# A change to a kernel

A Trainium2 kernel in raw Bass. Each change is traced through the code before it is run; then its result is given, and at the end why.

## The inputs

From the reference program:

~~~python
D_MODEL = 1024
BATCH = 1
SEQ = 256
DEPTH = 2
GRID_W = 64
CTX_LEN = 256
D_MIX = 1024
HEAD_DIM = 64
EPS = 1e-6
A_GROUPS = 4
A_WIDTH = A_GROUPS * HEAD_DIM
CHUNK = 128
B_HEADS = 8
B_KV_HEADS = 2
B_GROUP = B_HEADS // B_KV_HEADS
B_WIDTH = B_HEADS * HEAD_DIM
B_KV_WIDTH = B_KV_HEADS * HEAD_DIM
Q_BLOCK = 128
ATTN_SCALE = HEAD_DIM ** -0.5
ROPE_THETA = 10000.0
HALF_ROT = HEAD_DIM // 2
ROPE_FREQS = HALF_ROT // 2
C_HEADS = 4
C_WIDTH = C_HEADS * HEAD_DIM
M_CHUNK = 128
F_BIAS_LO = 3.0
F_BIAS_HI = 6.0
SPLIT_SIZES = (A_WIDTH, A_WIDTH, A_WIDTH,
               B_WIDTH, B_KV_WIDTH, B_KV_WIDTH, B_WIDTH,
               C_WIDTH, C_WIDTH, C_WIDTH, C_WIDTH, C_WIDTH, 4 * C_HEADS)
D_IN = 3 * A_WIDTH + 2 * B_WIDTH + 2 * B_KV_WIDTH + 5 * C_WIDTH + 4 * C_HEADS
N_MIXERS = 4
N_HEADS = D_MODEL // HEAD_DIM
RMS_EPS = 1e-6
NEG_INF = -1e30
ATTN_QBLOCK = 128
MOBA_BLOCK = 256
MOBA_TOPK = 3
MOBA_QCHUNK = 32
MLA_HEADS = N_HEADS
MLA_Q_LORA = 3 * D_MODEL // 8
def setup_inputs(seed=0):
    out = dict(first_inputs(seed))
    for name, value in second_inputs(seed + 1).items():
        if name != "x":
            out[name + "_2"] = value
    return out
def setup_inputs(seed=0):
    import zlib
    import numpy as np
    out = dict(_drawn_inputs(seed))
    spreads = {}
    factors = {'b_ada': 4.994,
     'g_norm': 6.622,
     'b_s': 8.0,
     'g_q': 8.0,
     'g_k': 8.0,
     'g_head': 8.0,
     'norm_mix_2': 5.507,
     'norm_final_2': 2.846,
     'b_q_norm_2': 8.0,
     'b_kv_norm_2': 8.0,
     'ffn_conv_b_2': 3.706}
    for name, (base, spread) in spreads.items():
        noise = np.random.default_rng([zlib.crc32(name.encode()), seed]).standard_normal(out[name].shape)
        drawn = base * np.exp(spread * noise) if base else spread * noise
        out[name] = jnp.asarray(drawn.astype(out[name].dtype))
    for name, factor in factors.items():
        out[name] = (out[name] * factor).astype(out[name].dtype)
    return out
~~~

## The kernel

This version passes the check below. Parts that the changes do not touch are left out, as marked.

~~~python
from contextlib import ExitStack
import numpy as np
import concourse.bass as bass
from concourse import mybir
F32 = mybir.dt.float32
F32R = mybir.dt.float32r
ALU = mybir.AluOpType
ACT = mybir.ActivationFunctionType
AXX = mybir.AxisListType.X
P = 128
D = 1024
KD = D // P
SEQ, CTX = 256, 256
T = SEQ + CTX
TT = T // P
# ... lines 16 to 31 left out
    at = 0
# ... lines 33 to 41 left out
    at = 0
# ... lines 43 to 50 left out
IDENT_AT = 320
FIRST_AT = IDENT_AT + P
def shape_constants():
# ... lines 54 to 62 left out
    row = np.arange(P)
    gate_row, max_row = row % 64 < 16, (row % 64 >= 32) & (row % 64 < 48)
    used = (gate_row | max_row)[:, None]
# ... lines 66 to 91 left out
ADA, IN, OUT, QKV, WO_A, LAT, UQ, UKV, WO_B, FFN_ORDER = 12, 13, 4, 12, 4, 3, 3, 2, 4, 33
# ... lines 93 to 101 left out
IN_NAMES = ("head0", "head1", "ck", "bq0", "bq1", "cq", "au", "av", "az", "bz0", "bz1", "cz", "co")
# ... lines 103 to 109 left out
class Signals:
# ... lines 111 to 119 left out
    def raises(self, key, by=1):
        sem = self.sem(key[0])
        self.value[key[0]] += by
        assert key not in self.reached, key
        self.reached[key] = self.value[key[0]]
        return sem, by
    def when(self, key):
        return self.sem(key[0]), 1 if self.known is None else self.known[key]
    def due(self, eng, *keys):
        points = []
        for key in keys:
            while not isinstance(key, list) and key in self.alias:
                key = self.alias[key]
            if isinstance(key, list):
                points += self.due(eng, *key)
            elif key is not None:
                sem, value = self.when(key)
                who = (str(eng.engine), key[0])
                if self.seen.get(who, 0) < value:
                    self.seen[who] = value
                    points.append((sem, value))
        return points
class Use:
    def __init__(self, mem, name, n, fill, free, before):
        self.mem, self.empty = mem, before
        kind = name.rstrip("0123456789")
        self.full = (f"{kind}_filled_by_{fill}", name, n)
        self.read = {who: (f"{kind}_read_by_{who}", name, n) for who in free}
# ... lines 148 to 150 left out
        self.name, self.mem, self.n, self.before = name, mem, 0, []
    def take(self, fill, free):
        u = Use(self.mem, self.name, self.n, fill, free, self.before)
        self.n += 1
        self.before = u.freed
        return u
# ... lines 157 to 159 left out
    def take(self, fill, free=("dve",)):
        self.n += 1
        return self.buffers[(self.n - 1) % len(self.buffers)].take(fill, free)
# ... lines 163 to 170 left out
def program(nc, known, stream, first, con, gate_b, b_s, w_s, last_gain, out):
    with ExitStack() as ctx:
        sg = Signals(nc, ctx, known)
        raises, when, due, alias = sg.raises, sg.when, sg.due, sg.alias
# ... lines 175 to 177 left out
        FIRST = sb("FIRST", [P, FIRST_AT + KD * T])
        X = FIRST[:, FIRST_AT:].rearrange("p (k t) -> p k t", t=T)
# ... lines 180 to 192 left out
        KDUP = sb("KDUP", [P, 2, T])
# ... lines 194 to 197 left out
        BS = sb("BS", [P, 2, 2, P])
        WST = sb("WST", [P, 4, P])
        MOD = sb("MOD", [P, 2, 24, 2])
        SINGLES = sb("SINGLES", [P, 16])
        EPST, MROW, MSUM = SINGLES[:, 0:1], SINGLES[:, 1:2], SINGLES[:, 8:16]
        GAIN = sb("GAIN", [P, 2, 2, KD])
        COND = sb("COND", [P, 2 * KD + 30])
# ... lines 205 to 207 left out
        STAT = sb("STAT", [P, 8, 2, 4])
# ... lines 209 to 222 left out
        def vec(name, k=0, n=1):
            return V[:, VEC[name] + k:VEC[name] + k + n]
# ... lines 225 to 228 left out
        def spread(ap, n, to):
            return ap.unsqueeze(2).broadcast_to([ap.shape[0], n, to])
# ... lines 231 to 233 left out
        ident = FIRST[:, IDENT_AT:FIRST_AT]
        QB, KB, CQ, CK, AU, AZ, BZ, CZ, CO = 0, 4, 5, 7, 9, 11, 13, 17, 19
# ... lines 236 to 243 left out
        BESIDE = ring_of(banks[2:8])
# ... lines 245 to 255 left out
        def take(n, split=True, at=None):
            got = []
            for j in range(n):
                c = Chunk()
                c.i = len(chunks)
                if at is None:
                    r = len(in_ring) % RAW
                    c.raw = raw[r]
                    c.loaded = (f"raw{r}_loaded", c.i)
                    c.before = in_ring[-RAW] if len(in_ring) >= RAW else None
                    in_ring.append(c)
                else:
                    c.raw = at[j]
                    c.loaded = (f"borrowed{c.i}_loaded", c.i)
                    c.before = None
                c.used = None
                c.n = CHUNK
                c.split = split
                if split:
                    c.s = len(split_list)
                    c.w = (whi[c.s % SPLIT], wlo[c.s % SPLIT])
                    c.hi = [("weight_hi_made", c.s, h) for h in range(2)]
                    c.lo = [("weight_lo_made", c.s, h) for h in range(2)]
                    split_list.append(c)
                chunks.append(c)
                got.append(c)
            return got
        done = {"hi": 0, "lo": 0}
        def split_hi(act, upto):
            while done["hi"] < min(2 * upto, 2 * len(split_list)):
                c, h = split_list[done["hi"] // 2], done["hi"] % 2
                for point in due(act, c.loaded):
                    act.wait_ge(*point)
                if c.s >= SPLIT:
                    for point in due(act, split_list[c.s - SPLIT].used):
                        act.wait_ge(*point)
                part = slice(h * c.n // 2, (h + 1) * c.n // 2)
                nc.scalar.activation(c.w[0][:, part], c.raw[:, part], ACT.Copy).then_inc(*raises(c.hi[h]))
                done["hi"] += 1
        def split_lo(dve, upto):
            while done["lo"] < min(2 * upto, 2 * len(split_list)):
                c, h = split_list[done["lo"] // 2], done["lo"] % 2
                for point in due(dve, c.loaded):
                    dve.wait_ge(*point)
                if c.s >= SPLIT:
                    for point in due(dve, split_list[c.s - SPLIT].used):
                        dve.wait_ge(*point)
                part = slice(h * c.n // 2, (h + 1) * c.n // 2)
                for point in due(dve, c.hi[h]):
                    dve.wait_ge(*point)
                nc.vector.tensor_tensor(c.w[1][:, part], c.raw[:, part], c.w[0][:, part].bitcast(F32),
                                        ALU.subtract).then_inc(*raises(c.lo[h]))
                done["lo"] += 1
# ... lines 309 to 312 left out
        def keep_clock(e, bank, n, *after):
            for point in due(e, ("ones_set",), *after):
                e.wait_ge(*point)
            for _ in range(n):
                mm = nc.tensor.matmul(bank[:, 0:P], ONES[:], ONES[:], start=True, stop=True, skip_group_check=True)
            return mm
        def tick(who):
            return raises((f"{who}_step", sg.value.get(f"{who}_step", 0) + 1))
        def ticked(who):
            return sg.sem(f"{who}_step"), sg.value[f"{who}_step"]
# ... lines 323 to 326 left out
        LN_EXP = "natural_log_exp_and_others"
        class AdaPair:
# ... lines 329 to 332 left out
            def take(self, ring, copied_by="dve"):
                self.row, self.turned = ring.take("pe", (copied_by,)), ring.take("pe", ("dve",))
            def multiply(self, e, n):
                c, row = self.cs[n], self.row
                for point in due(e, ("cond_made",), ("cond_padded",), c.loaded, row.empty):
                    e.wait_ge(*point)
                for k in range(KD):
                    j = k % 4
                    mm = nc.tensor.matmul(row.mem[32 * j:32 * j + 32, 256 * n:256 * (n + 1)],
                                          COND[:, 2 * k:2 * k + 32], c.raw[:, k * 256:(k + 1) * 256], start=(k < 4),
                                          stop=(k >= 4))
                mm.then_inc(*raises(c.used))
            def copy_rows(self, e, who="dve"):
                for point in due(e, self.cs[0].used, self.cs[1].used):
                    e.wait_ge(*point)
                copy_out(who, self.room, self.row.mem[:]).then_inc(*raises(self.row.read[who]))
            def turn(self, e):
                for point in due(e, self.row.freed, self.turned.empty, ("x0_loaded", 0)):
                    e.wait_ge(*point)
                for j, src in enumerate((2, 3, 0, 1) if self.i < 4 else range(4)):
                    mm = nc.tensor.transpose(self.turned.mem[:, P * j:P * (j + 1)], self.room[:, P * src:P * (src + 1)],
                                             ident)
                mm.then_inc(*raises(self.turned.full))
            def add_bias(self, e):
                l, i, u = self.l, self.i, self.turned
                for point in due(e, u.full, ("x0_loaded", 0)):
                    e.wait_ge(*point)
                nc.vector.tensor_reduce(
                    MSUM[:].rearrange("p (j v) -> p j v", v=2),
                    u.mem[:].rearrange("p (j g r) -> p j r g", g=4, r=32)[:, :, 0:2, :],
                    AXX, ALU.add).then_inc(*raises(u.read["dve"]))
                for point in due(e, u.freed):
                    e.wait_ge(*point)
                if i < 4:
                    bias = vec("b_ada", 24 * l, 24).rearrange("p (h j) -> p h j", h=3)[:, 0:2, 2 * i:2 * i + 2]
                    made = MOD[:, l].rearrange("p (h j) v -> p h j v", h=3)[:, 0:2, 2 * i:2 * i + 2, :]
                    x = MSUM[:].rearrange("p (h j v) -> p h j v", h=2, v=2)
                    bias = bias.unsqueeze(3).broadcast_to([P, 2, 2, 2])
                else:
                    at = 16 + 4 * (i - 4)
                    made, x = MOD[:, l, at:at + 4], MSUM[:].rearrange("p (j v) -> p j v", v=2)
                    bias = spread(vec("b_ada", 24 * l + at, 4), 4, 2)
                nc.vector.tensor_tensor(made, x, bias, ALU.add).then_inc(*raises(("shift_made", l, i)))
                if i < 4:
                    for point in due(e, ("shift_made", l, i)):
                        e.wait_ge(*point)
                    nc.vector.scalar_tensor_tensor(
                        GAIN[:, l, :, 2 * i:2 * i + 2].rearrange("p v k -> p k v"),
                        MOD[:, l, KD + 2 * i:KD + 2 * i + 2, :], 1.0, spread(vec("g_norm", KD * l + 2 * i, 2), 2, 2),
# ... lines 382 to 387 stand in the diff
                self.after = after
            def take_step(self, n):
                if n % 2 == 0 and n // 2 < len(self.pairs):
                    self.pairs[n // 2].take(self.ring)
            def split_first(self, e, who):
                pass
            def pe_step(self, e, n):
                if n % 2 == 0 and n > 0:
                    self.pairs[n // 2 - 1].turn(e)
                if n < 2 * len(self.pairs):
                    self.pairs[n // 2].multiply(e, n % 2)
            def step(self, e, who, n):
                if who == "dve":
                    if n % 2 == 0 and n > 0:
                        self.pairs[n // 2 - 1].add_bias(e)
                    if n % 2:
                        self.pairs[n // 2].copy_rows(e)
                split = split_hi if who == "act" else split_lo
                if n == self.steps - 2:
                    split(e, self.after.s + 0.5)
        def start(pairs):
# ... lines 409 to 412 left out
            sq[-1].freed[:] = [tot.full]
            ri = tile.take("act", ("dve",))
            others = ring_of([b for b in tile.buffers if b.mem is not ri.mem])
            tmp = [others.take("dve", ("act", "dve")) for _ in range(KD)]
# ... lines 417 to 422 stand in the diff
                nc.tensor.matmul(tot.mem[:], ONES[:], sq[k].mem[:], start=k == 1, stop=k == KD - 1).then_inc(
                    *raises(sq[k].read["pe"] if k < KD - 1 else tot.full))
            def pe(e):
                first = s.first
                by_token, keys = first.jobs[0:TT], first.jobs[TT]
# ... lines 428 to 443 stand in the diff
                pairs[1].turn(e)
                for j in (*by_token[2:], keys):
                    first.fill_part(e, j, (1,))
                pairs[2].multiply(e, 0)
                pairs[2].multiply(e, 1)
                for j in by_token[0:3]:
                    first.fill_part(e, j, (2,))
                pairs[2].turn(e)
                for j in (by_token[3], keys):
                    first.fill_part(e, j, (2,))
                for j in (*by_token, keys):
                    first.fill_part(e, j, (3,))
                pairs[3].multiply(e, 0)
                pairs[3].multiply(e, 1)
                for j in by_token[0:2]:
                    first.fill_part(e, j, (4,))
                pairs[3].turn(e)
                for j in (*by_token[2:], keys):
                    first.fill_part(e, j, (4,))
# ... lines 463 to 480 stand in the diff
                        nc.vector.scalar_tensor_tensor(tmp[k].mem[:, q], X[:, k, q], GAIN[:, 0, v, k:k + 1],
                                                       ri.mem[:, q], ALU.mult, ALU.mult).then_inc(
# ... lines 483 to 515 stand in the diff
                split_hi(e, 1.5)
                pairs[2].copy_rows(e, "act")
                split_hi(e, 2)
                act_operand(e, 2)
                pairs[3].copy_rows(e, "act")
                act_operand(e, 3)
                split_hi(e, 3)
            def dve(e):
                nc.vector.memset(ONES[:], 1.0).then_inc(*raises(("ones_set",)))
                nc.vector.memset(EPST[:], EPS).then_inc(*raises(("eps_set",)))
                nc.vector.memset(COND[:, 16:], 0.0).then_inc(*raises(("cond_padded",)))
                nc.vector.memset(VA[:], 1.0).then_inc(*raises(("va_ones_set",)))
                nc.vector.memset(STATE[:], 0.0).then_inc(*raises(("state_zeroed",)))
                nc.vector.memset(ROWMAX[:], 0.0).then_inc(*raises(("row_maxima_zeroed",)))
                for k in range(1, KD, 2):
                    for point in due(e, sq[k - 1].full, sq[k].full):
# ... lines 532 to 547 stand in the diff
                pairs[1].add_bias(e)
                dve_scale(e, 1)
                dve_operand(e, 1)
                split_lo(e, 1.5)
                pairs[2].add_bias(e)
                dve_scale(e, 2)
                dve_operand(e, 2)
                split_lo(e, 2)
                pairs[3].add_bias(e)
                dve_scale(e, 3)
                dve_operand(e, 3)
# ... lines 559 to 564 stand in the diff
                self.l, self.wo, self.gain_ready = l, wo, gain_ready
                self.last = wo.jobs[-1]
                wo.until, wo.after_act = len(wo.jobs) - 1, self.square
                self.sq = [tile.take("act", ("pool" if 0 < k < KD - 2 else "pe",)) for k in range(KD)]
                self.tot = [ABANK.take("pe", ("act",)) for _ in range(2)]
                self.ri = tile.take("act", ("dve",))
                others = ring_of([b for b in tile.buffers if b.mem is not self.ri.mem])
                self.tmp = [others.take("dve", ("act", "dve")) for _ in range(KD)]
# ... lines 573 to 575 left out
                self.ri.freed[:] = [self.tmp[-1].full]
                self.half = [slice(SEQ * v, SEQ * v + SEQ) for v in range(2)]
                self.squared = lambda k, v: ("last_squared", l, k, v) if k >= KD - 2 else self.sq[k].full
                self.block_half = lambda k: [("norm_hi_made", l, k, 0), ("norm_lo_made", l, k, 0)]
# ... lines 580 to 608 left out
            def root(self, e, v):
# ... lines 610 to 612 left out
                nc.scalar.activation(x[:, q], u.mem[:, 0:SEQ], ACT.Ln, bias=EPST[:, 0:1], scale=1.0 / D).then_inc(
# ... lines 614 to 616 left out
                nc.scalar.activation(x[:, q], x[:, q], ACT.Exp, scale=-0.5).then_inc(*raises(("norm_root", self.l, v)))
            def upper(self, e, k, v):
# ... lines 619 to 621 left out
                nc.scalar.activation(OPH[:, k, q], self.tmp[k].mem[:, q], ACT.Identity,
                                     bias=MOD[:, self.l, k, v:v + 1]).then_inc(*raises(("norm_hi_made", self.l, k, v)))
# ... lines 624 to 647 left out
            def scale(self, e, k, v):
                q, u = self.half[v], self.tmp[k]
                if k == KD - 1:
                    room = self.block_half(0) if v == 0 else self.block(0)
                else:
                    room = [self.sq[k + 1].read["pool"] if k + 1 < KD - 2 else self.summed[v]]
# ... lines 654 to 676 left out
        class SquareSum:
# ... lines 678 to 683 left out
            def square(self, e, k):
                for point in due(e, self.sq[k].empty):
                    e.wait_ge(*point)
                nc.scalar.activation(self.sq[k].mem[:, 0:SEQ], self.src(k), ACT.Square).then_inc(*raises(self.sq[k].full))
# ... lines 688 to 734 left out
        def inverse_root(e, name, out, src, scale, ready, read):
            for point in due(e, ready, ("eps_set",)):
                e.wait_ge(*point)
            bias = EPST[:, 0:1] if scale is not None else 0.0
# ... lines 739 to 742 left out
            nc.scalar.activation(out, out, ACT.Exp, scale=-0.5).then_inc(*raises(("factor_made", name)))
        def scaled_operand(name, src, nk, gain, ready, op_free, lo, dst=0, summed=None, gain_ready=None, given_by=None):
# ... lines 745 to 805 left out
        def product(name, jobs, op_block, bank=None):
# ... lines 807 to 841 left out
            def fill_part(e, j, ks):
# ... lines 843 to 849 left out
                if j.frees_head and ks[-1] == 3:
                    mm.then_inc(*raises(j.head[0].used))
# ... lines 852 to 908 left out
        def tm_parts(c, lo, n, tts, at=0, first_token=0):
            return [(c, lambda m, i=i: m[:, at + i * n:at + (i + 1) * n], KD,
                     lambda k, tt=tt: (op(k, first_token + tt * P, P), cols(c, k, lo, n))) for i, tt in enumerate(tts)]
        def fill(who, e, t, ins_out, ins_in, u):
            for point in due(e, t.empty):
                e.wait_ge(*point)
            copy_out(who, ins_out, ins_in).then_inc(*raises(t.full))
        def copy_out(who, ins_out, ins_in, func=ACT.Copy, scale=1.0):
            if who == "act":
                return nc.scalar.activation(ins_out, ins_in, func, scale=scale)
            return nc.vector.tensor_copy(ins_out, ins_in)
        def projections(l, op_block, chunks_in):
            n = T if l == 0 else SEQ
            cs = dict(zip(IN_NAMES, chunks_in))
            s = Piece()
            def to(at, who, func=ACT.Copy, tokens=n):
                def evict(e, u, t, view):
                    dst = proj(at, 2)[:, :, 0:tokens] if t is None else proj(at + t)[:, 0, :]
                    copy_out(who, dst, view, func).then_inc(*raises(u.read[who]))
# ... lines 928 to 1009 left out
        class HeadNorms:
# ... lines 1011 to 1025 left out
            def scale(self, b):
# ... lines 1027 to 1033 left out
                def act(e):
# ... lines 1035 to 1041 left out
                    nc.scalar.activation(t.mem[:, 0:m], t.mem[:, 0:m], ACT.Exp, scale=-0.5).then_inc(
# ... lines 1043 to 1050 left out
            def rotate_keys(self):
                l, st, t = self.l, stage(f"k{self.l}_rotate"), self.t["k"]
                plain = [BESIDE.take("pe", ("dve",)) for _ in range(2)]
                turned = [BESIDE.take("pe", ("dve",)) for _ in range(2)]
                self.k_ready = t.freed
                def pe(e):
# ... lines 1057 to 1061 left out
                    for kv in range(2):
                        for point in due(e, ("head_scaled", l, "k"), plain[kv].empty, turned[kv].empty):
                            e.wait_ge(*point)
                        twice(turned[kv].mem[:, 0:SEQ], con_("rot16"), kv, kn[:, 0:SEQ]).then_inc(*raises(turned[kv].full))
                        twice(plain[kv].mem[:], ident, kv, kn).then_inc(*raises(plain[kv].full))
                def dve(e):
                    for kv in range(2):
# ... lines 1069 to 1071 left out
                        nc.vector.tensor_tensor(tv, turned[kv].mem[:, 0:SEQ], con_("sin1"), ALU.mult).then_inc(
# ... lines 1073 to 1075 left out
                        nc.vector.tensor_copy(KDUP[:, kv, SEQ:T], plain[kv].mem[:, SEQ:T]).then_inc(*tick("dve"))
# ... lines 1077 to 1083 left out
            def rotate(self, b):
                l, (at, m, g, ready), st, t = self.l, self.blocks[b], stage(f"q{self.l}_rotate"), self.t[b]
                turned = self.ring.take("pe", ("dve",))
                x = proj(at)[:, 0, 0:SEQ]
                self.q_ready[b] = t.freed
                def pe(e):
                    for point in due(e, ("head_scaled", l, b), turned.empty):
                        e.wait_ge(*point)
                    nc.tensor.matmul(turned.mem[:, 0:SEQ], con_("rot16"), x, start=True, stop=True).then_inc(
                        *raises(turned.full))
                def dve(e):
                    for point in due(e, turned.full):
                        e.wait_ge(*point)
                    nc.vector.tensor_tensor(t.mem[:, 0:SEQ], turned.mem[:, 0:SEQ], con_("sin1"), ALU.mult).then_inc(
                        *raises(turned.read["dve"]))
                    nc.vector.tensor_tensor(x, x, con_("cos1"), ALU.mult).then_inc(*tick("dve"))
                    for point in due(e, turned.freed):
                        e.wait_ge(*point)
                    e.wait_ge(*ticked("dve"))
# ... lines 1103 to 1106 left out
        class CausalPairs:
# ... lines 1108 to 1196 left out
            def act_step(self, e, what, p):
                if what == "exp":
                    for b, (at, n) in enumerate(((0, P), (P, SEQ))):
                        for r in range(2):
# ... lines 1201 to 1203 left out
                            nc.scalar.activation(self.E[p][r].mem[:, at:at + n], self.S[p][r].mem[:, at:at + n], ACT.Exp,
                                                 bias=STAT[:, p, 0, i:i + 1], accum_out=STAT[:, p, 1, i:i + 1]).then_inc(
# ... lines 1206 to 1229 left out
        class HeadPairs:
# ... lines 1231 to 1261 left out
            def turn(self, e, j):
                p, c0, kb0, nkb = self.blocks[j]
                for r in range(2):
                    for point in due(e, ("p_normed", self.name, j, r), self.T[j][r].empty):
                        e.wait_ge(*point)
                    for b in range(nkb):
                        mm = nc.tensor.transpose(self.T[j][r].mem[:, b * P:(b + 1) * P],
                                                 self.E[j][r].mem[:, b * P:(b + 1) * P], ident)
                    mm.then_inc(*raises(self.T[j][r].full))
# ... lines 1271 to 1298 left out
            def exps(self, e, j):
# ... lines 1300 to 1302 left out
                for r in range(2):
                    for point in due(e, self.E[j][r].empty, ("neg_max", self.name, j, r)):
                        e.wait_ge(*point)
                    nc.scalar.activation(self.E[j][r].mem[:, 0:n], self.S[j][r].mem[:, 0:n], ACT.Exp,
                                         bias=STAT[:, j % 8, 0, r:r + 1],
# ... lines 1308 to 1376 left out
        class Gmlp:
# ... lines 1378 to 1452 left out
            def gate(self):
# ... lines 1454 to 1456 left out
                def dve(e):
                    for j in range(2):
                        for point in due(e, self.bank[j].full, t1[j].empty, ("u_gated", l, j), ("b_s_loaded",)):
                            e.wait_ge(*point)
                        bias = BS[:, l, j, :].unsqueeze(1).broadcast_to([P, self.ntt, P])
# ... lines 1462 to 1470 left out
        class Recurrent:
# ... lines 1472 to 1785 left out
            def finish(self, tt):
# ... lines 1787 to 1808 left out
                def dve(e):
# ... lines 1810 to 1838 left out
                    nc.vector.reciprocal(RD[:], RD[:]).then_inc(*tick("dve"))
                    e.wait_ge(*ticked("dve"))
                    nc.vector.tensor_tensor(X8, X8, spread(RD[:].rearrange("p r d j -> p (r d j)"), 8, HD),
                                            ALU.mult).then_inc(*tick("dve"))
                    e.wait_ge(*ticked("dve"))
# ... lines 1844 to 1847 left out
        class RecurrentOut:
# ... lines 1849 to 1874 left out
            def scale(self):
                st, l, n, ng = stage(f"recurrent{self.l}_scale"), self.l, self.n, self.ng
                def act(e):
# ... lines 1878 to 1880 left out
                    nc.scalar.activation(self.r, self.r, ACT.Ln, bias=EPST[:, 0:1], scale=1.0 / HD).then_inc(
                        *raises(("h_log", l)))
                    e.wait_ge(*when(("h_log", l)))
                    nc.scalar.activation(self.r, self.r, ACT.Exp, scale=-0.5).then_inc(*raises(("h_rstd", l)))
# ... lines 1885 to 1891 left out
            def turn(self):
                st, l = stage(f"recurrent{self.l}_turn"), self.l
                self.bank = [self.ring.take("pe", ("dve",)) for _ in range(2)]
                def pe(e):
                    for j in range(2):
                        for point in due(e, ("h_normed", l, j), self.bank[j].empty):
                            e.wait_ge(*point)
                        for tt in range(self.ntt):
                            mm = nc.tensor.transpose(self.bank[j].mem[:, tt * P:(tt + 1) * P],
                                                     self.h[j][:, tt * P:(tt + 1) * P], ident)
                        mm.then_inc(*raises(self.bank[j].full))
                self.ready = [self.bank[j].freed if l else [("c_gated", l, j)] for j in range(2)]
                st.pe = pe
# ... lines 1905 to 2038 left out
        def moba_qkv(op_block, columns_ready, lo):
# ... lines 2040 to 2042 left out
            for name, c in zip(QKV_ORDER, take(QKV)):
                i = 4 * "qkv".index(name[0]) + int(name[1])
                if i < 8:
                    who = "act"
                    scale = HD ** -0.5 if i < 4 else 1.0
                    jobs += fm_jobs(c, SEQ, who, lambda e, u, t, v, i=i, who=who, scale=scale: copy_out(who, view[:, 2 * i:2 * i + 2, :], v, scale=scale).then_inc(*raises(u.read[who])), lo)
# ... lines 2049 to 2064 left out
        def rotate(name, n_groups, group, nb, lhsT, cos, sin, ready, tables_ready=None):
            s = Piece()
            bank, t = {}, {}
            cs = [x.unsqueeze(1).broadcast_to([x.shape[0], nb, SEQ]) for x in (cos, sin)]
# ... lines 2069 to 2084 left out
            def step(e, who, n):
# ... lines 2086 to 2089 left out
                if what == "turn":
                    for point in due(e, bank[i].full, t[i].empty, tables_ready):
                        e.wait_ge(*point)
                    nc.vector.tensor_tensor(tv, blocks_of(bank[i].mem), cs[1], ALU.mult).then_inc(
# ... lines 2094 to 2098 left out
            def pool_step(e, n):
                what, i = n
                if what == "turn":
                    for point in due(e, bank[i].full, tables_ready):
                        e.wait_ge(*point)
                    nc.gpsimd.tensor_tensor(group(i), group(i), cs[0], ALU.mult).then_inc(
# ... lines 2105 to 2108 left out
        def swap_by_dma(name, n_groups, group, cos, sin, ready, tables_ready):
            s = Piece()
            t = {i: SPARE.take("dma", ("dve",)) for g in range(n_groups // 2) for i in (g, g + n_groups // 2)}
            cs = [x.unsqueeze(1).broadcast_to([P, 2, SEQ]) for x in (cos, sin)]
# ... lines 2113 to 2127 left out
            def step(e, who, n):
# ... lines 2129 to 2132 left out
                if what == "turn":
                    for point in due(e, swapped(i)[3], tables_ready):
                        e.wait_ge(*point)
                    nc.vector.tensor_tensor(tv, tv, cs[1], ALU.mult).then_inc(*raises((f"{name}_times_sin", i)))
# ... lines 2137 to 2140 left out
            def pool_step(e, n):
                what, i = n
                if what == "turn":
                    for point in due(e, swapped(i)[3], tables_ready):
                        e.wait_ge(*point)
                    nc.gpsimd.tensor_tensor(group(i), group(i), cs[0], ALU.mult).then_inc(
# ... lines 2147 to 2150 left out
        def ffn(l, wo, op_free, lo, hidden):
# ... lines 2152 to 2154 left out
            op_block = operand.block
# ... lines 2156 to 2186 left out
            def narrow(e, c, ch):
# ... lines 2188 to 2200 left out
                mm.then_inc(*raises(ch.used))
            def by_token(e, c, ch):
                if c == 0:
                    for point in due(e, [a.empty for a in acc]):
                        e.wait_ge(*point)
                    for i, a in enumerate(acc):
                        for k in range(4):
                            nc.tensor.matmul(a.mem[:, k * P:(k + 1) * P], X[:, 4 * (i % 2) + k, P * (i // 2):P * (i // 2) + P],
                                             ident, start=k == 0, stop=False, skip_group_check=True)
# ... lines 2210 to 2219 left out
                mm.then_inc(*raises(ch.used))
            def pe(e):
                both = [(g[0], by["gate", 0]), (up[0], by["up", 0])]
# ... lines 2223 to 2241 left out
            def act(e):
# ... lines 2243 to 2246 left out
                for c in range(NF):
# ... lines 2248 to 2251 left out
                    for b in range(2):
                        nc.scalar.activation(t1[c].mem[:, b * SEQ:(b + 1) * SEQ],
                                                  pad[c % 2][:, b, 2:SEQ + 2], ACT.Identity,
                                                  bias=vec("conv_b", 22 * l + j + b),
                                                  scale=vec("conv_w", 66 * l + 44 + j + b)).then_inc(*raises(("newest_tap", l, c) if b else ("tap_made", l, c)))
# ... lines 2257 to 2393 left out
        def mla_shared_key(ready, factor_ready):
# ... lines 2395 to 2408 left out
            def pool(e):
                for point in due(e, bank.freed):
                    e.wait_ge(*point)
                nc.gpsimd.tensor_tensor(kr, kr, con_("cosm"), ALU.mult).then_inc(*tick("pool"))
                e.wait_ge(*ticked("pool"))
# ... lines 2414 to 2416 left out
                nc.gpsimd.tensor_tensor(kr, kr, factor(0), ALU.mult).then_inc(*raises(("shared_key_given",)))
            s.pe, s.dve, s.pool = pe, dve, pool
            return s
        x_loaded = lambda k: (f"x{k // 4}_loaded", 0)
        room = [flat(KDUP[:])[:, 512 * i:512 * (i + 1)] for i in range(2)]
# ... lines 2422 to 2433 stand in the diff
            if l == 0:
                nm = start(pairs)
            else:
                nm = HalvesNorm(l, wo, gain_made)
            pr = projections(l, nm.block, early + take(IN - len(early)))
            pr.product.limit = len(split_list)
            if l == 0:
                nm.first, early = pr.product, []
                ada = [take(2, False) for _ in range(ADA // 2 + 2)]
# ... lines 2443 to 2572 left out
            if l == 0:
                room = [proj(i)[:, 0, :] for i in (CK, CK + 1)]
# ... lines 2575 to 2627 left out
        def row_norm(ff):
            s = stage("last_norm")
            part, bias, inv = (STAT[:, i, 0, 0:4] for i in range(3))
            def act(e):
                for point in due(e, ("eps_set",)):
                    e.wait_ge(*point)
                for i, a in enumerate(ff.acc):
# ... lines 2635 to 2638 left out
                    if i % 2:
# ... lines 2640 to 2642 left out
                        nc.scalar.activation(inv[:, t:t + 1], part[:, i:i + 1], ACT.Ln, bias=bias[:, t:t + 1],
                                             scale=1.0 / D).then_inc(*raises(("row_log", t)))
                        e.wait_ge(*when(("row_log", t)))
                        nc.scalar.activation(inv[:, t:t + 1], inv[:, t:t + 1], ACT.Exp, scale=-0.5).then_inc(
# ... lines 2647 to 2732 left out
        at = CausalPairs("moba", [lambda p, r: (qkv.qk[rows(r), p, :], qkv.qk[rows(r), 8 + p, :])],
                         lambda b, h: qkv.v[:, b, h * HD:(h + 1) * HD],
                         lambda p: [rt.ready[p // 2], rt.ready[4 + p // 2]], lambda p: qkv.v_ready[p // 2],
                         "act", "dve", low)
# ... lines 2737 to 2802 left out
        made = [latent_operand((sumkv, opkv, (1,))), latent_operand((sumkv, opkv, (0,)), (sumq, opq, (2,))),
# ... lines 2804 to 2832 left out
        at = CausalPairs("mla", [lambda p, r: (QN[rows(r), block_of[f"n{p}"], :], KN[rows(r), p, :]),
                                 lambda p, r: (QN[few_rows(p, r), block_of[f"r{p // 2}"], :], lat(5)[few_rows(p, r)])],
                         lambda b, h: V3[:, b, h * HD:(h + 1) * HD],
                         lambda p: [given[f"n{p}"], rq.ready[p // 2], mk[p // 2].u.freed, ("shared_key_given",)],
                         lambda p: [mv[2 * (p // 4) + t].u.freed for t in range(2)], "dve", "pe", high)
# ... lines 2838 to 2840 left out
        full = lambda what, i: [(what, ("fill", i)), (what, ("act", i)), (what, ("dve", i))]
# ... lines 2842 to 2932 left out
def lay_out(i):
# ... lines 2934 to 2936 left out
    def blocks(w, cols):
        k, n = w.shape
        c = w.reshape(k // P, P, n // cols, cols).transpose(2, 1, 0, 3)
        return c.reshape(n // cols, P, -1)
    def padded(c):
        return np.concatenate([c, np.zeros((*c.shape[:-1], WIDE - c.shape[-1]), np.float32)], -1)
    def heads(w):
        at = [256 * IN_BLOCK[name] for name in ("bkv", "cv")] + [256 * IN]
        c = np.concatenate([w[:, at[0]:at[0] + P], w[:, at[1]:at[1] + 256], w[:, at[0] + P:at[0] + 256],
                            w[:, at[2]:at[2] + 16]], 1)
        return c.reshape(2, 4, P, HEAD).transpose(0, 2, 1, 3).reshape(2, P, WIDE)
    s = []
    for l in range(2):
        ada = blocks(a["w_ada"][l], 256)
        pairs = [4, 0, 5, 1, 6, 2, 7, 3, 8, 9, 10, 11]
# ... lines 2952 to 2958 stand in the diff
        s.append(blocks(a["w_out"][l], 256))
    qkv = a["a_w_qkv_2"][0]
    n = QKV // 3
    qkv_order = [n * "qkv".index(name[0]) + int(name[1]) for name in
                 ("q0", "k0", "v0", "q1", "k1", "q2", "k2", "q3", "k3", "v1", "v2", "v3")]
    s += [blocks(qkv, 256)[qkv_order], blocks(a["a_w_o_2"][0], 256)]
    def ffn_chunks(l):
        part = {"gate": blocks(a["ffn_w_gate_2"][l], 256), "up": blocks(a["ffn_w_up_2"][l], 256),
                "down": a["ffn_w_down_2"][l].reshape(NF, 2, P, D).transpose(0, 2, 1, 3).reshape(NF, P, -1)}
        return np.stack([part[what][c] for what, c in ffn_order()])
    s.append(ffn_chunks(0))
    w = a["b_w_in_2"][0]
    w = np.concatenate([w[:, :640]] + [w[:, 640:]] * 4, 1)
    s.append(blocks(w, 256)[::-1])
# ... lines 2973 to 3012 left out
~~~

## The check

Each version is built for the chip and then run in the instruction-level simulator with its race detector on. The run must end, and the outputs must be finite and agree with the reference within bounds. A version can fail by a data race, a semaphore race, a deadlock, NaN or inf, wrong values, a read of memory that it has not written, or a refusal by the build. The simulator fills memory that was never written with NaN and refuses most reads of bytes that still belong to an earlier tile.

## Change 1, to the kernel above

~~~diff
--- before.py
+++ after.py
@@ -382,6 +382,40 @@
                         ALU.add, ALU.mult).then_inc(*raises(("gain_made", l, i)))
             def made(self):
                 return [("gain_made" if self.i < 4 else "shift_made", self.l, self.i)]
+        class FirstPair(AdaPair):
+            def copy_rows(self, e, n):
+                for point in due(e, self.cs[n].used):
+                    e.wait_ge(*point)
+                q = slice(256 * n, 256 * n + 256)
+                copy_out("act", self.room[:, q], self.row.mem[:, q]).then_inc(
+                    *raises(self.row.read["act"] if n else ("first_rows_copied", 0)))
+            def turn(self, e, n):
+                ready = [self.row.read["act"], ("first_rows_summed", 0)] if n else ("first_rows_copied", 0)
+                for point in due(e, ready, self.turned.empty, ("x0_loaded", 0)):
+                    e.wait_ge(*point)
+                for j, src in enumerate((1, 0)):
+                    mm = nc.tensor.transpose(self.turned.mem[:, 256 * n + P * j:256 * n + P * j + P],
+                                             self.room[:, 256 * n + P * src:256 * n + P * src + P], ident)
+                mm.then_inc(*raises(self.turned.full if n else ("first_rows_turned", 0)))
+            def add_bias(self, e, n):
+                u, q = self.turned, slice(256 * n, 256 * n + 256)
+                for point in due(e, u.full if n else ("first_rows_turned", 0), ("x0_loaded", 0)):
+                    e.wait_ge(*point)
+                x = MSUM[:, 4 * n:4 * n + 4].rearrange("p (j v) -> p j v", v=2)
+                nc.vector.tensor_reduce(x, u.mem[:, q].rearrange("p (j g r) -> p j r g", g=4, r=32)[:, :, 0:2, :],
+                                        AXX, ALU.add).then_inc(*raises(u.read["dve"] if n else ("first_rows_summed", 0)))
+                for point in due(e, u.read["dve"] if n else ("first_rows_summed", 0)):
+                    e.wait_ge(*point)
+                bias = vec("b_ada", 0, 24).rearrange("p (h j) -> p h j", h=3)[:, 0:2, n:n + 1]
+                made = MOD[:, 0].rearrange("p (h j) v -> p h j v", h=3)[:, 0:2, n:n + 1, :]
+                x = x.unsqueeze(2)
+                nc.vector.tensor_tensor(made, x, bias.unsqueeze(3).broadcast_to([P, 2, 1, 2]), ALU.add).then_inc(
+                    *raises(("first_shift_made", n)))
+                for point in due(e, ("first_shift_made", n)):
+                    e.wait_ge(*point)
+                nc.vector.scalar_tensor_tensor(
+                    GAIN[:, 0, :, n:n + 1].rearrange("p v k -> p k v"), MOD[:, 0, KD + n:KD + n + 1, :], 1.0,
+                    spread(vec("g_norm", n, 1), 1, 2), ALU.add, ALU.mult).then_inc(*raises(("first_gain_made", n)))
         class AdaBeside:
             def __init__(self, pairs, ring, after):
                 self.pairs, self.ring, self.steps = pairs, ring, 2 * len(pairs) + 1
@@ -417,6 +451,7 @@
             ri.freed[:] = [tmp[-1].full]
             for p in pairs:
                 p.take(spare_banks, "act")
+            gain_of = lambda k: ("first_gain_made", k) if k < 2 else pairs[k // 2].made()
             def add_squares(e, k):
                 for point in due(e, tot.empty, ("ones_set",), sq[k - 1].read["dve"]):
                     e.wait_ge(*point)
@@ -428,16 +463,18 @@
                 keep_clock(e, pairs[0].row.mem, 32, pairs[0].row.empty)
                 add_squares(e, 1)
                 add_squares(e, 3)
-                pairs[0].multiply(e, 0)
                 add_squares(e, 5)
                 add_squares(e, 7)
+                pairs[0].multiply(e, 0)
+                keep_clock(e, pairs[0].turned.mem, 5, pairs[0].turned.empty)
+                pairs[0].turn(e, 0)
                 pairs[0].multiply(e, 1)
-                keep_clock(e, pairs[0].turned.mem, 3, pairs[0].turned.empty)
-                pairs[0].turn(e)
-                keep_clock(e, pairs[1].turned.mem, 6, pairs[1].turned.empty)
-                pairs[1].multiply(e, 0)
+                pairs[0].turn(e, 1)
+                for j in by_token[0:2]:
+                    j.op_block = s.block_half
                 for j in (*by_token, keys):
                     first.fill_part(e, j, (0,))
+                pairs[1].multiply(e, 0)
                 pairs[1].multiply(e, 1)
                 for j in by_token[0:2]:
                     first.fill_part(e, j, (1,))
@@ -463,18 +500,18 @@
                 for k in range(5, KD):
                     for j in (*by_token, keys):
                         first.fill_part(e, j, (k,))
-            def act_operand(e, i):
-                for k in (2 * i, 2 * i + 1):
-                    for point in due(e, tmp[k].full):
-                        e.wait_ge(*point)
+            def act_operand(e, i, which=(0, 1)):
+                for k in (2 * i + n for n in which):
                     for v in range(2):
+                        for point in due(e, tmp[k].full if v else ("scaled_half", k)):
+                            e.wait_ge(*point)
                         q = slice(256 * v, 256 * v + 256)
                         nc.scalar.activation(OPH[:, k, q], tmp[k].mem[:, q], ACT.Identity,
                                              bias=MOD[:, 0, k, v:v + 1]).then_inc(
                             *raises(tmp[k].read["act"] if v else ("first_hi_half", k)))
             def dve_scale(e, i, which=(0, 1)):
                 for k in (2 * i + n for n in which):
-                    for point in due(e, x_loaded(k), ri.full, pairs[i].made(), tmp[k].empty):
+                    for point in due(e, x_loaded(k), ri.full, gain_of(k), tmp[k].empty):
                         e.wait_ge(*point)
                     for v in range(2):
                         q = slice(256 * v, 256 * v + 256)
@@ -483,33 +520,45 @@
                             *raises(tmp[k].full if v else ("scaled_half", k)))
             def dve_operand(e, i, which=(0, 1)):
                 for k in (2 * i + n for n in which):
-                    for point in due(e, tmp[k].full, tmp[k].read["act"]):
-                        e.wait_ge(*point)
                     for v in range(2):
+                        for point in due(e, tmp[k].full, tmp[k].read["act"] if v else ("first_hi_half", k)):
+                            e.wait_ge(*point)
                         q = slice(256 * v, 256 * v + 256)
                         nc.vector.scalar_tensor_tensor(OPL[:, k, q], tmp[k].mem[:, q], MOD[:, 0, k, v:v + 1],
                                                        OPH[:, k, q].bitcast(F32), ALU.add, ALU.subtract).then_inc(
                             *raises(tmp[k].read["dve"] if v else ("first_lo_half", k)))
+            cond = vec("cond", 0, 16).rearrange("p (v k) -> p k v", v=2)
+            def dve_cond(e):
+                x = COND[:, 0:16]
+                for point in due(e, ("cond_exp_made",), ("x0_loaded", 0)):
+                    e.wait_ge(*point)
+                nc.vector.tensor_scalar(x, x, 1.0, None, ALU.add).then_inc(*tick("dve"))
+                e.wait_ge(*ticked("dve"))
+                nc.vector.reciprocal(x, x).then_inc(*tick("dve"))
+                e.wait_ge(*ticked("dve"))
+                y = x.rearrange("p (k v) -> p k v", v=2)
+                nc.vector.tensor_tensor(y, y, cond, ALU.mult).then_inc(*raises(("cond_made",)))
             def act(e):
+                nc.scalar.preload_act_table_set(LN_EXP)
                 e.wait_ge(*when(("x0_loaded", 0)))
-                nc.scalar.activation(COND[:, 0:16].rearrange("p (k v) -> p k v", v=2),
-                                     vec("cond", 0, 16).rearrange("p (v k) -> p k v", v=2), ACT.Silu).then_inc(
-                    *raises(("cond_made",)))
-                nc.scalar.preload_act_table_set(LN_EXP)
+                nc.scalar.activation(COND[:, 0:16].rearrange("p (k v) -> p k v", v=2), cond, ACT.Exp, scale=-1.0).then_inc(
+                    *raises(("cond_exp_made",)))
                 for k in range(KD):
                     for point in due(e, x_loaded(k), sq[k].empty):
                         e.wait_ge(*point)
                     nc.scalar.activation(sq[k].mem[:], X[:, k, :], ACT.Square).then_inc(*raises(sq[k].full))
+                split_hi(e, 0.5)
                 for point in due(e, tot.full, ri.empty, ("eps_set",)):
                     e.wait_ge(*point)
                 nc.scalar.activation(ri.mem[:], tot.mem[:], ACT.Ln, bias=EPST[:, 0:1],
                                      scale=1.0 / D).then_inc(*raises(tot.read["act"]))
-                pairs[0].copy_rows(e, "act")
                 for point in due(e, tot.freed):
                     e.wait_ge(*point)
                 nc.scalar.activation(ri.mem[:], ri.mem[:], ACT.Exp, scale=-0.5).then_inc(*raises(ri.full))
-                split_hi(e, 0.5)
-                act_operand(e, 0)
+                pairs[0].copy_rows(e, 0)
+                pairs[0].copy_rows(e, 1)
+                act_operand(e, 0, (0,))
+                act_operand(e, 0, (1,))
                 split_hi(e, 1)
                 pairs[1].copy_rows(e, "act")
                 act_operand(e, 1)
@@ -532,16 +581,19 @@
                         e.wait_ge(*point)
                     nc.vector.tensor_tensor(sq[k].mem[:], sq[k].mem[:], sq[k - 1].mem[:], ALU.add).then_inc(
                         *raises(sq[k - 1].read["dve"]))
+                    if k == 1:
+                        dve_cond(e)
+                split_lo(e, 0.5)
                 for l in range(2):
                     g = vec("g_qk", 2 * l)
                     nc.vector.tensor_scalar(g, g, HD ** -0.5, None, ALU.mult).then_inc(*tick("dve"))
                     e.wait_ge(*ticked("dve"))
                 nc.vector.tensor_tensor(GFM[:], vec("g_final", 0, KD), vec("norm_mix", 0, KD),
                                         ALU.mult).then_inc(*raises(("gain_product",)))
-                pairs[0].add_bias(e)
+                pairs[0].add_bias(e, 0)
                 dve_scale(e, 0, (0,))
-                split_lo(e, 0.5)
                 dve_operand(e, 0, (0,))
+                pairs[0].add_bias(e, 1)
                 dve_scale(e, 0, (1,))
                 dve_operand(e, 0, (1,))
                 split_lo(e, 1)
@@ -559,6 +611,7 @@
                 split_lo(e, 3)
             s.pe, s.act, s.dve = pe, act, dve
             s.block = lambda k: tmp[k].freed
+            s.block_half = lambda k: [("first_hi_half", k), ("first_lo_half", k)]
             return s
         class HalvesNorm:
             def __init__(self, l, wo, gain_ready):
@@ -2422,12 +2475,13 @@
         pairs = []
         early = []
         area = [[PROJ[:, i * CHUNK:(i + 1) * CHUNK]] for i in range(5)]
+        early += take(1)
         for i, at in enumerate(((None, area[0]), (area[1], area[2]), (area[3], area[4]), (None, None))):
             scale = take(1, False, at=at[0])
             shift = take(1, False, at=at[1])
-            if i in (0, 2):
+            if i == 2:
                 early += take(1)
-            pairs.append(AdaPair(0, i, scale + shift, room[i % 2]))
+            pairs.append((AdaPair if i else FirstPair)(0, i, scale + shift, room[i % 2]))
         gate_made = {}
         for l in range(2):
             n = T
@@ -2952,7 +3006,8 @@
         h = heads(a["w_in"][l])
         w_in = blocks(a["w_in"][l][:, :IN * 256], 256)[[IN_BLOCK[name] for name in IN_NAMES[2:]]]
         if l == 0:
-            s += [ada[pairs[:2]], h[:1], ada[pairs[2:6]], h[1:], ada[pairs[6:8]], w_in, ada[pairs[8:]],
+            both = np.concatenate([a["w_ada"][0][:, at + P * k:at + P * k + P] for k in range(2) for at in (D, 0)], 1)
+            s += [h[:1], blocks(both, 256), ada[pairs[2:6]], h[1:], ada[pairs[6:8]], w_in, ada[pairs[8:]],
                   blocks(a["w_ada"][1], 256)[pairs]]
         else:
             s += [h, w_in]
~~~

### Trace

1. The diff, in order.
- `FirstPair`: splits pair 0's row copy, turn and bias into halves n=0,1. It touches row bank, `turned` bank, `room`, `MSUM`, `MOD`, `GAIN`, and new semaphores `first_rows_copied`, `first_rows_turned`, `first_rows_summed`, `first_shift_made`, `first_gain_made`.
- `gain_of`: the key `dve_scale` waits on.
- `pe`: squares first, then multiply 0, five clock matmuls, turn 0, multiply 1, turn 1; `op_block` of two token jobs changed; pair 1's multiply moved after the k=0 fills.
- `act_operand`, `dve_operand`: waits per half; `dve_scale`: waits on `gain_of(k)`.
- `dve_cond` and ACT: Silu becomes Exp on ACT plus add, reciprocal and multiply on DVE; `split_hi(0.5)` moves earlier and the row copies follow the root.
- DVE: `dve_cond` at k==1, `split_lo(0.5)` earlier, two `add_bias` calls.
- `s.block_half` added.
- `take` order: head0 first. `lay_out`: head first, then two mixed ada chunks.

2. Does the stream still match the takes? Takes: head0, pair 0 (2), pair 1 (2), pair 2 (2), head1, pair 3 (2). Stream: `h[:1]`, `blocks(both, 256)`, `ada[pairs[2:6]]` (4), `h[1:]`, `ada[pairs[6:8]]`. They match. `both` concatenates scale0, shift0, scale1, shift1 at 128 columns each, so 512 columns make two chunks: [scale0, shift0] and [scale1, shift1]. `early` is still head0, head1, agreeing with `IN_NAMES`. The per-item padding is left out.

3. Which half is which after `turn`? Row columns 256n..256n+127 hold scale, the next 128 hold shift. `enumerate((1, 0))` puts shift at j=0 and scale at j=1. The bias view is `(h j)` with h=0 shift and h=1 scale, taken `[:, 0:2, n:n+1]`, so [P,2,1]; with `unsqueeze(3)` it is [P,2,1,1], broadcast to [P,2,1,2]. `made` is [P,2,1,2]; `x.unsqueeze(2)` is [P,2,1,2]. `GAIN` reads `MOD[:, 0, KD + n]`, the scale entry. Shapes and meaning agree. The reduce input for 256 columns is j=2, g=4, r=32, cut to [P,2,2,4], giving [P,2,2]; it sums the four 32-row groups that `multiply` writes.

4. Row bank collision: does PE's multiply 1 write the bank while ACT copies half 0? PE issues `turn(e, 0)` between them, and that waits for `("first_rows_copied", 0)`. Multiply 1 can begin only after the copy has completed. Its `start` clears written-bits across the bank in each quadrant, but the Trainium skill's PSUM page says bits, not data, are cleared, and half 0 was finished and copied. ACT's copy of half 1 waits on `cs[1].used`, raised by the last matmul of multiply 1. Afterwards `row.read["act"]` is raised only for n=1, so a next user of the bank is held long enough.

5. `turned` bank: the five clock matmuls are PE writes before PE transposes. DVE reduces columns 0:256 after `first_rows_turned`. PE's turn 1 writes 256:512 of the same bank, which would collide with that read. Its `ready` list holds `("first_rows_summed", 0)`, raised by the reduce itself. `due` unpacks the nested list and handles the n=0 tuple as one key. DVE's second reduce waits `u.full`, raised at n=1. Closed.

6. `room`: ACT writes 256:512 while PE may read 0:256; disjoint. Pair 2 reuses `room[0]`. Its copy waits for pair 2's `used`, and those matmuls follow turn 1 on PE. The TensorE page gives matmuls start and completion in program order.

7. `MSUM`: half 0 uses 0:4, half 1 uses 4:8. Pair 1 rewrites all eight, after DVE has waited on `first_shift_made` for both halves. The reduce's own result is waited on before the add, and the add before the `GAIN` operation, as the VectorE page demands for same-engine read-after-write.

8. Conditioning vector. ACT writes exp(-x) into `COND[:, 0:16]` in (k v) layout from the same permuted view as before. DVE forms 1+exp(-x), its reciprocal, then times x: x/(1+exp(-x)) is Silu. The add and the reciprocal are each followed by `e.wait_ge(*ticked("dve"))`, and `cond_made` is raised by the final product alone. The pad memset covers 16: only, so it is disjoint. PE waits on both `cond_made` and `cond_padded`. Operands are SBUF fp32, and each tensor input starts at partition 0. Table: `LN_EXP` contains exp and ln, while square, copy and identity-like functions appear in every set, so one preload is enough.

9. Could one semaphore now have two raisers? `cond_made` moved wholly from ACT to DVE; the new names each belong to one engine. `raises` asserts unique keys: `first_rows_copied` and `first_rows_turned` only at n=0; `first_gain_made` at 0 and 1. Total semaphores rise by six; the existing total is left out.

10. Half waits. ACT for v=0 waits `("scaled_half", k)`, raised by the DVE instruction that wrote that half; v=1 waits `tmp[k].full`. `MOD` was completed before DVE began its scale. DVE's operand for v=0 waits `tmp[k].full` and `first_hi_half`, the ACT instruction that wrote `OPH[:, k, 0:256]`; v=1 waits `tmp[k].read["act"]`. Both inputs exist.

11. `block_half` for tokens 0..255: job tt takes tokens from `tt * P`, so jobs 0 and 1 lie in half v=0. Both keys are raised for every k from 0 to 7. Jobs 2, 3 and `keys` keep `tmp[k].freed`. How `fill_part` reads `j.op_block` is left out; ignoring it would only wait longer.

12. Deadlock by queue. ACT: exp, squares, split half, Ln, Exp, copy 0, copy 1, operand 0. DVE: memsets, add k=1, cond, other adds, split lo, bias 0, scale 0, operand 0, bias 1, scale 1. PE: squares 1,3,5,7, multiply 0, turn 0, multiply 1, turn 1, fills k=0.
- PE squares need DVE adds, which need ACT squares and `cond_exp_made`, ACT's first compute instruction.
- ACT's Ln needs `tot.full` from PE's square 7, now before any multiply.
- DVE operand 0 needs ACT operand 0, which is behind copy 1, which needs multiply 1, which needs only turn 0 and so copy 0. Turn 1 needs DVE's reduce 0, earlier on DVE than operand 0. DVE bias 1 needs turn 1.
- Fill k=0 needs the first weight half, made on both engines before it.
No cycle appears.

13. Raw ring: head0 now holds the first slot and pair 0's scale the second. Head0's raw slot is last read by `split_lo(e, 1)`, before pair 1's bias on DVE. Any ring of three or more slots is therefore served; `RAW` and the loader are left out.

14. Removed waits: `pairs[0].made()` keys are no longer raised. `gain_of` replaces the printed use for k=0,1, and k≥2 still goes through `made()`. An unseen waiter on `("gain_made", 0, 0)` cannot be judged. The dropped clock matmuls on pair 1's `turned` bank waited on `turned.empty`; `AdaPair.turn` waits on it too.

15. Weighing: layout, shapes, bank turns and orders all close. The riskiest new access is PE's second transposition group into the bank DVE is reducing, closed by `("first_rows_summed", 0)` in `ready`; next is multiply 1 into the row bank, closed by turn 0's wait. Left-over risk sits in unseen loader lines and waiters. The forecast is a pass.

Verdict before the run: it passes the check (chance of passing: 85 in 100).

### Result

The version passed the check. It also gave the right result on a Trainium2 chip.

## Why change 1 passed

A near version failed with a data race:

~~~text
PsumBankConflict: PSUM bank conflict (core 0): PE WRITE(bank6) and the earlier DVE READ(bank6) both use PSUM bank 6, partitions 0-31, and nothing orders them: the earlier instruction is DVE instruction #18 and engine PE is only synchronized with DVE instructions through #13.
Prior Instruction I-10410 : DVE TensorReduce wait:S[first_rows_turned]>=1 out=[dt.float32@SINGLES_set+8:[[16, 128], [1, 4]]] in=[dt.float32@bank6_set:[[1024, 128], [128, 2], [1, 2], [32, 4]]] op=AluOpType.add axis=AxisListType.X  update:S[first_rows_summed]++1
[cut]
~~~

From that version to this one:

~~~diff
--- before.py
+++ after.py
@@ -391,6 +391,6 @@
                     *raises(self.row.read["act"] if n else ("first_rows_copied", 0)))
             def turn(self, e, n):
-                for point in due(e, self.row.read["act"] if n else ("first_rows_copied", 0), self.turned.empty,
-                                 ("x0_loaded", 0)):
+                ready = [self.row.read["act"], ("first_rows_summed", 0)] if n else ("first_rows_copied", 0)
+                for point in due(e, ready, self.turned.empty, ("x0_loaded", 0)):
                     e.wait_ge(*point)
                 for j, src in enumerate((1, 0)):
~~~

The risky place is pair 0's `turned` bank, now used in two halves. `pairs[0].turn(e, 1)` transposes into columns 256:512. DVE's `add_bias(e, 0)` may still be reducing columns 0:256 of that same PSUM bank and partitions. By the Trainium skill's PSUM page, the rule is bank × quadrant, so disjoint columns do not help.

The closing line is `ready = [self.row.read["act"], ("first_rows_summed", 0)] if n else ("first_rows_copied", 0)`. The reduce itself raises `first_rows_summed`, so its completion gates PE.

For n=1 the near version waited on `self.row.read["act"]`, `self.turned.empty` and `("x0_loaded", 0)`. The first gives PE the ACT copy of the second half, and none of the three says anything about the DVE reduce. Its message names the DVE TensorReduce that waits on `first_rows_turned` and raises `first_rows_summed`, reading bank6 and conflicting with a PE write to bank6. It says PE was synchronized with DVE only through #13, while the reduce is #18. The PE instruction is cut from the message; it is likely a transpose of `turn(e, 1)`.

The row bank needs no such extra key. `pairs[0].multiply(e, 1)` follows `turn(e, 0)`, which waits on `("first_rows_copied", 0)` before PE goes on. DVE's second reduce waits on `u.full`, raised at n=1.

The trace in hindsight. Step 5 decided it: it saw that the second transposes share the bank with DVE's reduce and closed it with `("first_rows_summed", 0)`, exactly the near version's missing wait.

Step 12 is false in "which needs only turn 0": `multiply(e, 1)` also waits on `c.loaded` for `cs[1]`, and on the conditioning keys. No cycle follows from it.

Step 6 is false in "while PE may read 0:256": ACT's second copy waits on `cs[1].used`, raised by the last matmul of `multiply(e, 1)`, and `turn(e, 0)` precedes that on PE, so its reads are over. The conclusion holds.

Step 8's "square" in every set goes beyond the ScalarE page, which names relu, copy, identity and abs.

Steps 2, 11, 12, 13 and 14 rest partly on left-out lines: padding, `fill_part`, `RAW`, the loader and unseen waiters. The pass settles these for this build.

To carry over. When one use of a PSUM bank is split into halves, check that each later write to the bank waits for the other engine's read of the earlier half, since disjoint columns in the same bank and quadrant still collide.
